# A change to a kernel

A Trainium2 kernel in raw Bass. Each change is traced through the code before it is run; then its result is given, and at the end why.

## The inputs

From the reference program:

~~~python
D_MODEL = 1024
BATCH = 1
SEQ = 1024
DEPTH = 2
DEC_BATCH = 8
DEC_SEQ = 8
PAST_LEN = 8192
PAGE_SIZE = 128
HEAD_DIM = 64
A_WIDTH = D_MODEL // 4
B_WIDTH = D_MODEL // 2
C_WIDTH = D_MODEL - A_WIDTH - B_WIDTH
A_HEADS = A_WIDTH // HEAD_DIM
B_HEADS = B_WIDTH // HEAD_DIM
B_KV_HEADS = B_HEADS // 2
C_HEADS = C_WIDTH // HEAD_DIM
MIX_WIDTH = A_WIDTH + B_WIDTH + C_WIDTH
IDX_HEADS = 8
IDX_DIM = 64
TOPK_MAX = 256
Q_BLOCK = 128
ROT_DIM = HEAD_DIM // 4
ROPE_THETA = 500000.0
MLSTM_CHUNK = 64
DECAY_LORA = 64
AAA_LORA = 64
GATE_LORA = 128
RWKV_LN_EPS = 64e-5
NORM_EPS = 1e-6
D_FF = ((8 * D_MODEL + 767) // 768) * 256
A_SPLITS = (A_WIDTH, A_WIDTH, A_WIDTH, A_WIDTH, 2 * A_HEADS)
B_SPLITS = (B_WIDTH, B_KV_HEADS * HEAD_DIM, B_KV_HEADS * HEAD_DIM,
            IDX_HEADS * IDX_DIM, IDX_DIM, IDX_HEADS)
C_SPLITS = (C_WIDTH, C_WIDTH, C_WIDTH, DECAY_LORA, AAA_LORA, GATE_LORA)
A_PROJ = sum(A_SPLITS)
B_PROJ = sum(B_SPLITS)
C_PROJ = sum(C_SPLITS)
~~~

The reference program's inputs, by name, type and shape:

~~~text
x_prompt: float32 [1, 1024, 1024]
x_sample: float32 [8, 8, 1024]
cache_k: float32 [2, 640, 128, 4, 64]
cache_v: float32 [2, 640, 128, 4, 64]
cache_idx_k: float32 [2, 640, 128, 64]
state_mlstm_C: float32 [2, 8, 4, 64, 64]
state_mlstm_n: float32 [2, 8, 4, 64]
state_mlstm_m: float32 [2, 8, 4]
state_rwkv_shift: float32 [2, 8, 1024]
state_rwkv_S: float32 [2, 8, 4, 64, 64]
page_table: int32 [8, 64]
norm_mix: float32 [2, 1024]
w_in: float32 [2, 1024, 3664]
mlstm_gate_b: float32 [2, 8]
mlstm_norm: float32 [2, 256]
rwkv_mu: float32 [2, 1024]
rwkv_w0: float32 [2, 256]
rwkv_w2: float32 [2, 64, 256]
rwkv_a0: float32 [2, 256]
rwkv_a2: float32 [2, 64, 256]
rwkv_g2: float32 [2, 128, 256]
rwkv_k_k: float32 [2, 256]
rwkv_k_a: float32 [2, 256]
rwkv_r_k: float32 [2, 4, 64]
rwkv_ln_w: float32 [2, 256]
rwkv_ln_b: float32 [2, 256]
w_out: float32 [2, 1024, 1024]
norm_ffn: float32 [2, 1024]
w_gate: float32 [2, 1024, 2816]
w_up: float32 [2, 1024, 2816]
w_down: float32 [2, 2816, 1024]
norm_final: float32 [1024]
~~~

## The kernel

This version passes the check below. Parts that the changes do not touch are left out, as marked.

~~~python
from contextlib import ExitStack
import math
import numpy as np
import concourse.bass as bass
from concourse import mybir
F32 = mybir.dt.float32
U32 = mybir.dt.uint32
I32 = mybir.dt.int32
ALU = mybir.AluOpType
ACT = mybir.ActivationFunctionType
AX = mybir.AxisListType.X
P = 128
# ... lines 13 to 22 left out
HD = 64
# ... lines 24 to 64 left out
    def sem(self, name):
        s = self.nc.alloc_semaphore(name=f"{name}_{self.nc.next_id()}")
        self.sems.append(s)
        return s
# ... lines 69 to 78 left out
    def __init__(self, eng, sem, base=0):
        self.eng, self.sem, self.base, self.n = eng, sem, base, 0
# ... lines 81 to 105 left out
def stage_front(nc, l, io, sc, const):
# ... lines 107 to 132 left out
    with Stage(nc) as st:
# ... lines 134 to 179 left out
        (g_loaded, ws_loaded, angles, sumsq, root, normed, xT_psum, nT_ready, chunk_done, chunk_out, rotated, turned, turned_out, chain_s, fixed) = (st.sem(n) for n in (
# ... lines 181 to 190 left out
        with nc.Block() as block:
# ... lines 192 to 413 left out
            def _(act):
# ... lines 415 to 421 left out
                def turn_in(o):
                    t = ORDER[o]
                    act.wait_ge(xT_psum, 2 * o + 2)
                    act.activation(nT[:, 4:8, t * P:(t + 1) * P], pt[1][:, :, :], ACT.Copy).then_inc(nT_ready, 1)
                def evict(u):
# ... lines 427 to 432 left out
                    act.activation(pr[u % PR][:, 0:cw], pp[u % 2][:, 0:cw], ACT.Copy).then_inc(chunk_out, 1)
# ... lines 434 to 442 left out
                def copy_kt(J):
# ... lines 444 to 446 left out
                    act.activation(kt[J % 2][HD:P, :, :], pt[1][0:HD, :, :], ACT.Copy).then_inc(kt_r, 1)
# ... lines 448 to 471 left out
            def _(dve):
                chain = Chain(dve, chain_s)
# ... lines 474 to 636 left out
def stage_mlstm(nc, l, io, sc, const):
    H1 = HD + 1
    CHAINED = 21
    def group(seqs, W, tiles, row0, tag):
        G, L = seqs, W // seqs
        with Stage(nc) as st:
# ... lines 643 to 734 left out
            def body(i):
                S_ = st.sem
# ... lines 737 to 740 left out
                kw_r, st_p, chain_s, ms_r, rt_r, og_e, y_r = S_("kw_ready"), S_("state_psum"), S_("dve_chain"), S_("ms"), S_("root"), S_("og_exp"), S_("y_ready")
# ... lines 742 to 745 left out
                    def at(sem, n):
                        return next((m for s_, m in added if s_ is sem), 1) * t + n
# ... lines 748 to 751 left out
                with nc.Block() as block:
                    @block.sync
                    def _(sp):
# ... lines 755 to 758 left out
                        for t in range(T):
                            sp.wait_ge(y_r, t + 2)
# ... lines 761 to 766 left out
                    def _(pe):
                        def tile(t, b_):
                            at, a = counts(t), a_s[b_]
                            pe.wait_ge(y_r, t + 1)
# ... lines 771 to 824 left out
                    def _(act):
                        def tile(t, b_):
                            at, a = counts(t), a_s[b_]
                            act.wait_ge(y_r, t + 1)
                            act.wait_ge(qk_p, at(qk_p, 1))
                            act.activation(qk[:, :, :], pq[:, :, 0:W], ACT.Copy).then_inc(qk_r, 1)
# ... lines 831 to 846 left out
                    def _(dve):
                        def tile(t, b_):
                            at, a = counts(t), a_s[b_]
                            chain = Chain(dve, chain_s, CHAINED * t)
# ... lines 851 to 932 left out
                            dve.tensor_tensor(yo[b_][0:W, :], og[0:W, 1, :], h[0:W, :, :].rearrange("p h d -> p (h d)"), ALU.mult).then_inc(y_r, 1)
                            assert T == 1 or chain.n == CHAINED
                        dve.memset(yo[0][:, :], 0.0).then_inc(y_r, 1)
# ... lines 936 to 975 left out
def stage_rwkv(nc, l, io, sc, const):
    CHAINED = 30
    def group(seqs, W, tiles, row0, tag):
        G = seqs
        C = CHUNK if G == 1 else DT
        NC = W // C
        NG = 1 if G == 1 else G
        levels = int(math.log2(C))
        m_strict, m_incl = (STRICT64, INCL64) if G == 1 else (STRICT8, INCL8)
        with Stage(nc) as st:
# ... lines 986 to 1004 left out
            dc = st.sb("chunk_decay", [HD, CH, NC])
# ... lines 1006 to 1016 left out
            Y = st.sb("Yl", [P, CH, W])
            Mn = st.sb("Mn", [P, CH, W])
            U = st.sb("U", [P, CH, HD])
            Wv = st.sb("Wv", [P, CH, HD])
            GT = st.sb("GT", [HD, CH, W])
# ... lines 1022 to 1030 left out
            def hw(t, W_=W):
                return t[0:W_, 0:CH * W].rearrange("p (h t) -> p h t", h=CH)
            def hv(t, n=W):
                return t[0:n, 0:CH * HD].rearrange("p (h v) -> p h v", h=CH)
# ... lines 1035 to 1040 left out
            with nc.Block() as block:
# ... lines 1042 to 1056 left out
                def _(dve):
# ... lines 1058 to 1060 left out
                    else:
                        dve.memset(gm[:, :, :, :, :], 0.0).then_inc(copied, 1)
                        for bb in range(G):
                            dve.wait_ge(turned, bb + 1)
                            dve.tensor_copy(ST[:, :, bb, :], hv(bk[bb % 2], HD)).then_inc(copied, 1)
# ... lines 1066 to 1077 left out
            def body(i):
                S_ = st.sem
                shifted, lora_in, lora_p, lora_T, lora_o, g_out = (S_(n) for n in ("shifted", "lora_in", "lora_T_psum", "lora_T", "lora_out", "g_out"))
                z_r, sig_r, ld_r, cum_p, ce_r, exp_r, dc_p, dc_r = (S_(n) for n in ("z_ready", "sig_ready", "ld_ready", "cum_psum", "cum_excl", "exp_ready", "dc_psum", "dc_ready"))
                ss_r, nrm_r, til_r, tT_p, tT_r, prod, prod_r = (S_(n) for n in ("ss", "norm", "tilde", "tilde_T_psum", "tilde_T", "product", "product_out"))
                Mn_r, Y_p, Y_r, X_p, X_r = (S_(n) for n in ("level_mask", "Y_psum", "Y_ready", "X_psum", "X_ready"))
                U_p, U_r, W_p, W_r, sa_p, sa_r, S_p, S_r, y_p = (S_(n) for n in ("U_psum", "U_ready", "W_psum", "W_ready", "sa_psum", "sa_ready", "S_psum", "S_ready", "y_psum"))
                var_r, std_r, y_r, chain_s, msk_r = (S_(n) for n in ("var", "std", "y_ready", "dve_chain", "masked"))
                x_loaded, stored = ([st.sem(f"{n}{b}") for b in range(2)] for n in ("x_loaded", "stored"))
                added = ((lora_o, 2), (til_r, 4), (tT_p, 4), (tT_r, 4), (prod, 5), (prod_r, 5), (Mn_r, levels - 1), (Y_p, levels - 1), (Y_r, levels - 1),
                         (X_p, 2 * levels - 3), (X_r, 2 * levels - 1), (W_p, 2), (W_r, 2), (sa_p, NC), (sa_r, NC), (S_p, NC), (S_r, NC))
                def counts(t):
                    def at(sem, n):
                        return next((m for s_, m in added if s_ is sem), 1) * t + n
# ... lines 1092 to 1095 left out
                with nc.Block() as block:
                    @block.sync
                    def _(sp):
# ... lines 1099 to 1103 left out
                        for t in range(T):
                            sp.wait_ge(y_r, t + 2)
# ... lines 1106 to 1110 left out
                    def _(act):
                        def tile(t, b):
                            at, x = counts(t), xs[b]
                            act.wait_ge(y_r, t + 1)
                            act.wait_ge(shifted, at(shifted, 1))
                            act.activation(lg[:, 0, 0:HD], x[:, 3 * CW:3 * CW + HD], ACT.Tanh)
                            act.activation(lg[:, 0, HD:P], x[:, 3 * CW + HD:3 * CW + P], ACT.Copy)
                            act.activation(lg[:, 1, :], x[:, 3 * CW + P:C_PROJ], ACT.Sigmoid).then_inc(lora_in, 1)
                            act.wait_ge(lora_p, at(lora_p, 1))
                            act.activation(lT[:, :, :], bk[0][:, 0:2 * W].rearrange("p (a t) -> p a t", a=2), ACT.Copy).then_inc(lora_T, 1)
                            act.wait_ge(lora_o, at(lora_o, 2))
                            act.activation(gg[0:W, :], bk[2][0:W, 0:CW], ACT.Copy).then_inc(g_out, 1)
# ... lines 1123 to 1131 left out
                            act.activation(dc[:, :, :], bk[4][0:HD, 0:CH * NC].rearrange("p (h c) -> p h c", h=CH), ACT.Exp).then_inc(dc_r, 1)
                            for n, b_ in enumerate((5, 6, 7, 0)):
                                act.wait_ge(tT_p, at(tT_p, n + 1))
                                act.activation(tT[:, n, :, :], hw(bk[b_], HD), ACT.Copy).then_inc(tT_r, 1)
                            act.wait_ge(var_r, at(var_r, 1))
                            act.activation(sm[0:W, 5, :], sm[0:W, 4, :], ACT.Sqrt, bias=const["lneps"][0:W, 0:1], scale=1.0 / HD).then_inc(std_r, 1)
                        each_tile(act, tile)
                    @block.tensor
                    def _(pe):
                        def tile(t, b):
                            at, x = counts(t), xs[b]
                            pe.wait_ge(y_r, t + 1)
# ... lines 1144 to 1152 left out
                            which = masks[0:W, CHUNK_OF if G == 1 else SEQ_OF, 0:NC]
                            for hh in range(CH):
                                ins = pe.matmul(bk[4][0:HD, hh * NC:(hh + 1) * NC], ld[0:W, hh * HD:(hh + 1) * HD], which, start=True, stop=True)
# ... lines 1156 to 1167 left out
                            for j in range(1, levels):
                                pe.wait_ge(X_r, at(X_r, 2 * j))
                                pe.wait_ge(Mn_r, at(Mn_r, j))
                                for hh in range(CH):
                                    ins = pe.matmul(bk[7][0:W, hh * W:(hh + 1) * W], Mn[0:W, hh, :], X[0:W, hh, :], start=True, stop=True)
                                ins.then_inc(Y_p, 1)
                                pe.wait_ge(Y_r, at(Y_r, j))
                                if j == 1:
                                    pe.wait_ge(dc_r, at(dc_r, 1))
                                if j < levels - 1:
                                    for hh in range(CH):
                                        ins = pe.matmul(bk[0][0:W, hh * W:(hh + 1) * W], XT[0:W, hh, :], Y[0:W, hh, :], start=True, stop=True)
                                    ins.then_inc(X_p, 1)
                                for hh in range(CH):
                                    ins = pe.matmul(bk[4][0:W, hh * W:(hh + 1) * W], Y[0:W, hh, :], XT[0:W, hh, :], start=True, stop=True)
                                ins.then_inc(X_p, 1)
                            pe.wait_ge(prod_r, at(prod_r, 5))
# ... lines 1185 to 1187 left out
                            ins.then_inc(U_p, 1)
                            pe.wait_ge(X_r, at(X_r, 2 * levels - 1))
                            for hh in range(CH):
                                ins = pe.matmul(bk[3][0:HD, hh * W:(hh + 1) * W], til[0:W, 0, hh * HD:(hh + 1) * HD], XT[0:W, hh, :], start=True, stop=True)
                            ins.then_inc(W_p, 1)
                            pe.wait_ge(U_r, at(U_r, 1))
                            for hh in range(CH):
                                ins = pe.matmul(bk[2][0:W, hh * HD:(hh + 1) * HD], XT[0:W, hh, :], U[0:W, hh, :], start=True, stop=True)
                            ins.then_inc(W_p, 1)
                            pe.wait_ge(W_r, at(W_r, 2))
                            if G == 1:
                                for c in range(NC):
                                    cs = slice(c * C, (c + 1) * C)
                                    if c:
                                        pe.wait_ge(S_r, at(S_r, c))
                                    for hh in range(CH):
                                        ins = pe.matmul(bk[5][cs, hh * HD:(hh + 1) * HD], GT[:, hh, cs], ST[:, hh, 0, :], start=True, stop=True)
                                    ins.then_inc(sa_p, 1)
                                    for hh in range(CH):
                                        pe.matmul(bk[6][cs, hh * HD:(hh + 1) * HD], tT[:, 3, hh, cs], ST[:, hh, 0, :], start=True, stop=True)
                                    pe.wait_ge(sa_r, at(sa_r, c + 1))
# ... lines 1209 to 1212 left out
                                    ins.then_inc(S_p, 1)
                            else:
# ... lines 1215 to 1218 left out
                                ins.then_inc(sa_p, 1)
# ... lines 1220 to 1222 left out
                                pe.wait_ge(sa_r, at(sa_r, 1))
# ... lines 1224 to 1228 left out
                                ins.then_inc(S_p, 1)
# ... lines 1230 to 1232 left out
                            ins.then_inc(y_p, 1)
                        each_tile(pe, tile)
                    @block.vector
                    def _(dve):
                        def tile(t, b):
                            at, x = counts(t), xs[b]
                            chain = Chain(dve, chain_s, CHAINED * t)
# ... lines 1240 to 1272 left out
                            chain(dve.tensor_copy(LT[R_, :, :], hw(bk[1])))
                            dve.tensor_tensor(Mn[R_, :, :], LT[R_, :, :], mask4(LEVEL_ST + 1), ALU.mult).then_inc(Mn_r, 1)
                            chain(dve.tensor_tensor(XT[R_, :, :], LT[R_, :, :], mask4(LEVEL_ST), ALU.mult))
                            idb = ident[0:W, 0:W].unsqueeze(1).to_broadcast([W, CH, W])
                            dve.tensor_tensor(XT[R_, :, :], XT[R_, :, :], idb, ALU.add).then_inc(X_r, 1)
                            dve.wait_ge(prod, at(prod, 2))
                            chain(dve.tensor_tensor(X[R_, :, :], hw(bk[2]), mask4(LEVEL_TS), ALU.mult))
                            dve.tensor_tensor(X[R_, :, :], X[R_, :, :], idb, ALU.add).then_inc(X_r, 1)
                            for j in range(1, levels):
                                if j == 1:
                                    for n, (b_, mk) in enumerate(((3, m_strict), (5, m_incl), (6, m_incl))):
                                        dve.wait_ge(prod, at(prod, 3 + n))
                                        ins = dve.tensor_tensor(MT[R_, n, :, :], hw(bk[b_]), mask4(mk), ALU.mult)
                                        ins.then_inc(prod_r, 1 if n < 2 else 3)
                                dve.wait_ge(Y_p, at(Y_p, j))
                                dve.tensor_copy(Y[R_, :, :], hw(bk[7])).then_inc(Y_r, 1)
                                if j < levels - 1:
                                    dve.tensor_tensor(Mn[R_, :, :], LT[R_, :, :], mask4(LEVEL_ST + j + 1), ALU.mult).then_inc(Mn_r, 1)
                                    dve.wait_ge(X_p, at(X_p, 2 * j))
                                    dve.tensor_tensor(X[R_, :, :], hw(bk[0]), X[R_, :, :], ALU.add).then_inc(X_r, 1)
                                else:
                                    dve.wait_ge(X_p, at(X_p, 2 * j - 1))
                                dve.tensor_tensor(XT[R_, :, :], hw(bk[4]), XT[R_, :, :], ALU.add).then_inc(X_r, 1)
                            dve.wait_ge(U_p, at(U_p, 1))
                            dve.tensor_copy(U[R_, :, :], hv(bk[1])).then_inc(U_r, 1)
                            dve.wait_ge(W_p, at(W_p, 1))
                            dve.tensor_copy(GT[:, :, :], hw(bk[3], HD)).then_inc(W_r, 1)
                            dve.wait_ge(W_p, at(W_p, 2))
                            dve.tensor_copy(Wv[R_, :, :], hv(bk[2])).then_inc(W_r, 1)
                            dve.wait_ge(W_r, at(W_r, 2))
                            if G == 1:
                                for c in range(NC):
                                    cs = slice(c * C, (c + 1) * C)
                                    dve.wait_ge(sa_p, at(sa_p, c + 1))
                                    dve.tensor_tensor(sa[cs, :, :], bk[5][cs, 0:CW].rearrange("p (h v) -> p h v", h=CH), Wv[cs, :, :], ALU.add).then_inc(sa_r, 1)
                                    dve.wait_ge(S_p, at(S_p, c + 1))
                                    chain(dve.tensor_tensor(ST[:, :, 0, :], hv(bk[7], HD), ST[:, :, 0, :], ALU.add))
                                    dve.tensor_tensor(ST[:, :, 0, :], ST[:, :, 0, :], dc[:, :, c:c + 1].to_broadcast([HD, CH, HD]), ALU.mult).then_inc(S_r, 1)
                            else:
                                for k, src in enumerate((GT, tT[:, 3])):
# ... lines 1313 to 1317 left out
                                dve.wait_ge(sa_p, at(sa_p, 1))
                                dve.tensor_tensor(sa[R_, :, :], hv(bk[5]), Wv[R_, :, :], ALU.add).then_inc(sa_r, 1)
                                dve.wait_ge(sa_r, at(sa_r, 1))
# ... lines 1321 to 1324 left out
                                dve.wait_ge(S_p, at(S_p, 1))
# ... lines 1326 to 1328 left out
                            dve.wait_ge(y_p, at(y_p, 1))
                            chain(dve.tensor_copy(y[R_, :, :], hv(bk[6])))
                            chain(dve.tensor_tensor(y[R_, :, :], hv(bk[0]), y[R_, :, :], ALU.add))
# ... lines 1332 to 1336 left out
                            dve.tensor_reduce(sm[R_, 4, :], yq[R_, :, :], AX, ALU.add).then_inc(var_r, 1)
                            dve.wait_ge(std_r, at(std_r, 1))
# ... lines 1339 to 1345 left out
                            dve.tensor_tensor(yo[b][R_, :, :], y[R_, :, :], h4(gg[R_, :]), ALU.mult).then_inc(y_r, 1)
                            assert T == 1 or chain.n == CHAINED
                        dve.memset(yo[0][:, :, :], 0.0).then_inc(y_r, 1)
# ... lines 1349 to 1357 left out
            stored = st.sem("stored")
            with nc.Block() as block:
                @block.tensor
                def _(pe):
                    for bb in range(NG):
                        if bb >= 2:
                            pe.wait_ge(copied, bb - 1)
                        for k in range(CH):
                            ins = pe.transpose(bk[bb % 2][0:HD, k * HD:(k + 1) * HD], ST[:, k, bb, :], ident[0:HD, 0:HD])
                        ins.then_inc(turned, 1)
                @block.vector
                def _(dve):
                    for bb in range(NG):
                        dve.wait_ge(turned, bb + 1)
                        dve.tensor_copy(nat[:, bb, :, :], hv(bk[bb % 2], HD)).then_inc(copied, 1)
                @block.sync
                def _(sp):
                    sp.wait_ge(copied, NG)
                    for bb in range(NG):
                        sp.dma_start(layer(io[tag + "_rwkv_S"], l)[bb].rearrange("h v k -> v h k"), nat[:, bb]).then_inc(stored, 16)
                    sp.wait_ge(stored, 16 * NG)
    group(DB, NS, 1, SEQ, "s")
def interleave(*costs):
    done = [0.0] * len(costs)
    at = [0] * len(costs)
    total = [sum(c) for c in costs]
    order = []
    while any(n < len(c) for n, c in zip(at, costs)):
        w = min((w for w in range(len(costs)) if at[w] < len(costs[w])), key=lambda w: done[w] / total[w])
        done[w] += costs[w][at[w]]
        at[w] += 1
        order.append(w)
    return order
def walk(order, *strands):
    for w in order:
        next(strands[w])
    for s in strands:
        assert next(s, None) is None
# ... lines 1396 to 1402 stand in the diff
    wa2 = st.sb("wa2", [P, 2 * CW])
    g2 = st.sb("g2", [P, CW])
    ST = st.sb("ST", [HD, CH, HD])
    nat = st.sb("S_natural", [HD, CH, HD])
    xs = [st.sb(f"pc_tile{b}", [P, C_PROJ]) for b in range(2)]
    pvs = [st.sb(f"prev_tile{b}", [P, C_PROJ]) for b in range(2)]
    yo = [st.sb(f"y_out{b}", [P, CH, HD]) for b in range(2)]
    dl = st.sb("delta", [P, C_PROJ])
    lg = st.sb("lora_in", [P, 2, P])
    lT = st.sb("lora_T", [P, 2, W])
    sg = st.sb("sig", [P, 2, CW])
    zz = st.sb("z", [P, 2 * CW])
    ld = st.sb("log_decay", [P, CW])
    gg = st.sb("g_gate", [P, CW])
    ex = st.sb("expo", [P, 3, CW])
    ce = st.sb("cum_excl", [P, CW])
    dc = st.sb("chunk_decay", [HD, CH, NC])
    kk = st.sb("kk", [P, CW])
    tt = st.sb("tmp", [P, CW])
    ck = st.sb("k_new", [P, CW])
    sm = st.sb("small", [P, 10, CH])
    bon = st.sb("bonus", [P, CH])
    til = st.sb("tilde", [P, 4, CW])
    tT = st.sb("tilde_T", [HD, 4, CH, W])
    LT = st.sb("LT", [P, CH, W])
    MT = st.sb("M_T", [P, 3, CH, W])
    X = st.sb("X", [P, CH, W])
    XT = st.sb("XT", [P, CH, W])
    Y = st.sb("Yl", [P, CH, W])
    Mn = st.sb("Mn", [P, CH, W])
    U = st.sb("U", [P, CH, HD])
    Wv = st.sb("Wv", [P, CH, HD])
    GT = st.sb("GT", [HD, CH, W])
    sa = st.sb("sa", [P, CH, HD])
    y = st.sb("y", [P, CH, HD])
    yq = st.sb("y_sq", [P, CH, HD])
    ident, masks = const["ident"], const["masks"]
# ... lines 1440 to 1447 stand in the diff
    added = ((lora_o, 2), (til_r, 4), (tT_p, 4), (tT_r, 4), (prod, 5), (prod_r, 3), (Mn_r, levels - 1), (Y_p, levels - 1), (Y_r, levels - 1),
             (X_p, 2 * levels - 3), (X_r, 2 * levels - 1), (W_p, 2), (W_r, 2), (sa_p, NC), (sa_r, NC), (S_p, NC), (S_r, NC))
    def counts(t):
        def at(sem, n):
            return next((m for s_, m in added if s_ is sem), 1) * t + n
        return at
    def hw(t, n=P):
        return t[0:n, 0:CH * W].rearrange("p (h t) -> p h t", h=CH)
    def hv(t, n=P):
        return t[0:n, 0:CH * HD].rearrange("p (h v) -> p h v", h=CH)
    def mask4(k):
        return masks[:, k:k + 1, :].to_broadcast([P, CH, W])
    def sync(sp):
        def load(t):
            b = t % 2
            sp.dma_start(xs[b][:, :], sc["pc"][t * P:(t + 1) * P, :]).then_inc(x_loaded[b], 16)
            sp.dma_start(pvs[b][:, :], sc["prev"][t * P:(t + 1) * P, :]).then_inc(x_loaded[b], 16)
        one = lambda n: layer(io[n], l)[0, :] if len(io[n].shape) == 2 else layer(io[n], l).rearrange("a b -> (a b)")
        load(0)
        for dst, src in ((vec["mu"][:, :], "rwkv_mu"), (vec["wa0"][:, 0:CW], "rwkv_w0"), (vec["wa0"][:, CW:2 * CW], "rwkv_a0"),
                         (vec["k_k"][:, :], "rwkv_k_k"), (vec["k_a"][:, :], "rwkv_k_a"), (vec["r_k"][:, :], "rwkv_r_k"),
                         (vec["ln_w"][:, :], "rwkv_ln_w"), (vec["ln_b"][:, :], "rwkv_ln_b")):
            sp.dma_start(dst, all_rows(one(src))).then_inc(loaded, 16)
        sp.dma_start(g2[:, :], layer(io["rwkv_g2"], l)).then_inc(loaded, 16)
        sp.wait_ge(zeroed, 1)
        sp.dma_start(wa2[0:HD, 0:CW], layer(io["rwkv_w2"], l)).then_inc(loaded, 16)
        sp.dma_start(wa2[HD:P, CW:2 * CW], layer(io["rwkv_a2"], l)).then_inc(loaded, 16)
        load(1)
        for t in range(NT):
            for k in range(STEPS):
                if k == 2 and t:
                    sp.wait_ge(y_r, t)
                    sp.dma_start(sc["y"][(t - 1) * P:t * P, AW + BW:D], yo[(t - 1) % 2][:, :, :].rearrange("p h d -> p (h d)")).then_inc(stored[(t - 1) % 2], 16)
                    if t + 1 < NT:
                        load(t + 1)
                yield
        sp.wait_ge(y_r, NT)
        sp.dma_start(sc["y"][(NT - 1) * P:NT * P, AW + BW:D], yo[(NT - 1) % 2][:, :, :].rearrange("p h d -> p (h d)")).then_inc(stored[(NT - 1) % 2], 16)
        sp.wait_ge(S_nat, 1)
        sp.dma_start(layer(io["p_rwkv_S"], l)[0].rearrange("h v k -> v h k"), nat[:, :, :]).then_inc(S_stored, 16)
        sp.wait_ge(S_stored, 16)
        for b in range(2):
            sp.wait_ge(stored[b], 8 * NT)
        yield
    def scalar(act):
        for t in range(NT):
            at, x = counts(t), xs[t % 2]
            act.wait_ge(y_r, t)
            act.wait_ge(shifted, at(shifted, 1))
            act.activation(lg[:, 0, 0:HD], x[:, 3 * CW:3 * CW + HD], ACT.Tanh)
            act.activation(lg[:, 0, HD:P], x[:, 3 * CW + HD:3 * CW + P], ACT.Copy)
            act.activation(lg[:, 1, :], x[:, 3 * CW + P:C_PROJ], ACT.Sigmoid).then_inc(lora_in, 1)
            yield
            act.wait_ge(lora_p, at(lora_p, 1))
            act.activation(lT[:, :, :], bk[0][:, 0:2 * W].rearrange("p (a t) -> p a t", a=2), ACT.Copy).then_inc(lora_T, 1)
            yield
            act.wait_ge(z_r, at(z_r, 1))
            act.activation(sg[:, :, :].rearrange("p a n -> p (a n)"), zz[:, :], ACT.Sigmoid).then_inc(sig_r, 1)
            act.wait_ge(lora_o, at(lora_o, 2))
            act.activation(gg[:, :], bk[2][:, 0:CW], ACT.Copy).then_inc(g_out, 1)
            act.wait_ge(ss_r, at(ss_r, 1))
            act.activation(sm[:, 1, :], sm[:, 0, :], ACT.Sqrt).then_inc(nrm_r, 1)
            yield
            yield
            act.wait_ge(ce_r, at(ce_r, 1))
            act.activation(ex[:, 0, :], bk[3][:, 0:CW], ACT.Exp)
            act.activation(ex[:, 1, :], bk[3][:, 0:CW], ACT.Exp, scale=-1.0)
            act.activation(ex[:, 2, :], ce[:, :], ACT.Exp).then_inc(exp_r, 1)
            act.wait_ge(dc_p, at(dc_p, 1))
            act.activation(dc[:, :, :], bk[0][0:HD, 0:CH * NC].rearrange("p (h c) -> p h c", h=CH), ACT.Exp).then_inc(dc_r, 1)
            yield
            for n, b_ in enumerate((1, 2, 3, 0)):
                act.wait_ge(tT_p, at(tT_p, n + 1))
# ... lines 1521 to 1528 stand in the diff
            yield
            yield
        yield
    def tensor(pe):
        def each(out, lhs, rhs):
            for hh in range(CH):
                ins = pe.matmul(out(hh), lhs(hh), rhs(hh), start=True, stop=True)
            return ins
        for t in range(NT):
            at, x = counts(t), xs[t % 2]
            cols = lambda b_, n=P: lambda hh: bk[b_][0:n, hh * W:(hh + 1) * W]
            vals = lambda b_, n=P: lambda hh: bk[b_][0:n, hh * HD:(hh + 1) * HD]
            V = lambda hh: x[:, 2 * CW + hh * HD:2 * CW + (hh + 1) * HD]
            pe.wait_ge(y_r, t)
            pe.wait_ge(lora_in, at(lora_in, 1))
            for n in range(2):
                ins = pe.transpose(bk[0][:, n * W:(n + 1) * W], lg[:, n, :], ident[:, :])
            ins.then_inc(lora_p, 1)
            yield
            if t == 0:
                pe.wait_ge(loaded, 16 * N_LOADED)
            pe.wait_ge(lora_T, at(lora_T, 1))
            pe.matmul(bk[1][:, :], lT[:, 0, :], wa2[:, :], start=True, stop=True).then_inc(lora_o, 1)
            pe.matmul(bk[2][:, 0:CW], lT[:, 1, :], g2[:, :], start=True, stop=True).then_inc(lora_o, 1)
            yield
            yield
            pe.wait_ge(ld_r, at(ld_r, 1))
            pe.matmul(bk[3][:, 0:CW], masks[:, INCL64, :], ld[:, :], start=True, stop=True).then_inc(cum_p, 1)
            each(lambda hh: bk[0][0:HD, hh * NC:(hh + 1) * NC], lambda hh: ld[:, hh * HD:(hh + 1) * HD], lambda hh: masks[:, CHUNK_OF, 0:NC]).then_inc(dc_p, 1)
            yield
            yield
            for n, b_ in enumerate((1, 2, 3, 0)):
                pe.wait_ge(til_r, at(til_r, n + 1))
                if n == 1:
                    pe.wait_ge(g_out, at(g_out, 1))
                elif n == 3:
                    pe.wait_ge(dc_r, at(dc_r, 1))
                for hh in range(CH):
                    ins = pe.transpose(bk[b_][0:HD, hh * W:(hh + 1) * W], til[:, n, hh * HD:(hh + 1) * HD], ident[:, :])
                ins.then_inc(tT_p, 1)
                if n % 2:
                    yield
            pe.wait_ge(tT_r, at(tT_r, 4))
            for n, (b_, a_, c_) in enumerate(((1, 1, 0), (2, 0, 1), (3, 2, 0), (0, 1, 3), (1, 2, 3))):
                if n == 4:
                    pe.wait_ge(Mn_r, at(Mn_r, 1))
                each(cols(b_), lambda hh: tT[:, a_, hh, :], lambda hh: tT[:, c_, hh, :]).then_inc(prod, 1)
                if n in (1, 3, 4):
                    yield
            for j in range(1, levels):
                pe.wait_ge(X_r, at(X_r, 2 * j))
                pe.wait_ge(Mn_r, at(Mn_r, j))
                each(cols(2), lambda hh: Mn[:, hh, :], lambda hh: X[:, hh, :]).then_inc(Y_p, 1)
                yield
                pe.wait_ge(Y_r, at(Y_r, j))
                if j < levels - 1:
                    each(cols(3), lambda hh: XT[:, hh, :], lambda hh: Y[:, hh, :]).then_inc(X_p, 1)
                each(cols(0), lambda hh: Y[:, hh, :], lambda hh: XT[:, hh, :]).then_inc(X_p, 1)
                yield
            pe.wait_ge(prod_r, at(prod_r, 3))
            each(vals(1), lambda hh: MT[:, 0, hh, :], V).then_inc(U_p, 1)
            pe.wait_ge(X_r, at(X_r, 2 * levels - 1))
            each(cols(3, HD), lambda hh: til[:, 0, hh * HD:(hh + 1) * HD], lambda hh: XT[:, hh, :]).then_inc(W_p, 1)
            yield
            pe.wait_ge(U_r, at(U_r, 1))
            each(vals(2), lambda hh: XT[:, hh, :], lambda hh: U[:, hh, :]).then_inc(W_p, 1)
            yield
            pe.wait_ge(W_r, at(W_r, 2))
            for c in range(NC):
                cs = slice(c * C, (c + 1) * C)
                if c or t:
                    pe.wait_ge(S_r, at(S_r, c))
                each(lambda hh: bk[1][cs, hh * HD:(hh + 1) * HD], lambda hh: GT[:, hh, cs], lambda hh: ST[:, hh, :]).then_inc(sa_p, 1)
                each(lambda hh: bk[0][cs, hh * HD:(hh + 1) * HD], lambda hh: tT[:, 3, hh, cs], lambda hh: ST[:, hh, :])
                yield
                pe.wait_ge(sa_r, at(sa_r, c + 1))
                for hh in range(CH):
                    pe.matmul(bk[3][0:HD, hh * HD:(hh + 1) * HD], til[cs, 1, hh * HD:(hh + 1) * HD], sa[cs, hh, :], start=True, stop=False)
                    ins = pe.matmul(bk[3][0:HD, hh * HD:(hh + 1) * HD], til[cs, 2, hh * HD:(hh + 1) * HD], x[cs, 2 * CW + hh * HD:2 * CW + (hh + 1) * HD], start=False, stop=True)
                ins.then_inc(S_p, 1)
                yield
            for hh in range(CH):
                pe.matmul(bk[2][:, hh * HD:(hh + 1) * HD], MT[:, 1, hh, :], sa[:, hh, :], start=True, stop=False)
                ins = pe.matmul(bk[2][:, hh * HD:(hh + 1) * HD], MT[:, 2, hh, :], V(hh), start=False, stop=True)
            ins.then_inc(y_p, 1)
            yield
            yield
            yield
            yield
        pe.wait_ge(S_r, NC * NT)
        pe.wait_ge(y_r, NT)
        for k in range(CH):
            ins = pe.transpose(bk[0][0:HD, k * HD:(k + 1) * HD], ST[:, k, :], ident[0:HD, 0:HD])
        ins.then_inc(S_turned, 1)
        yield
    def vector(dve):
# ... lines 1625 to 1631 left out
        for t in range(NT):
            at, b, x = counts(t), t % 2, xs[t % 2]
            chain = Chain(dve, chain_s, CHAINED * t)
# ... lines 1635 to 1645 left out
            dve.tensor_tensor(zz[:, :], bk[1][:, :], vec["wa0"][:, :], ALU.add).then_inc(z_r, 1)
            yield
            dve.wait_ge(sig_r, at(sig_r, 1))
            dve.tensor_scalar(ld[:, :], sg[:, 0, :], -math.exp(-0.5), None, ALU.mult).then_inc(ld_r, 1)
            dve.wait_ge(nrm_r, at(nrm_r, 1))
            chain(dve.tensor_scalar(sm[:, 2, :], sm[:, 1, :], 1e-12, None, ALU.max))
            chain(dve.reciprocal(sm[:, 3, :], sm[:, 2, :]))
            chain(dve.tensor_tensor(h4(kk[:, :]), h4(kk[:, :]), bc(sm[:, 3, :]), ALU.mult))
            yield
            dve.wait_ge(ld_r, at(ld_r, 1))
            dve.wait_ge(cum_p, at(cum_p, 1))
            dve.tensor_tensor(ce[:, :], bk[3][:, 0:CW], ld[:, :], ALU.subtract).then_inc(ce_r, 1)
            chain(dve.scalar_tensor_tensor(out=tt[:, :], in0=sg[:, 1, :], scalar=-1.0, in1=vec["k_a"][:, :], op0=ALU.add, op1=ALU.mult))
            chain(dve.scalar_tensor_tensor(out=ck[:, :], in0=tt[:, :], scalar=1.0, in1=x[:, CW:2 * CW], op0=ALU.add, op1=ALU.mult))
            chain(dve.tensor_tensor(zz[:, 0:CW], kk[:, :], sg[:, 1, :], ALU.mult))
            yield
            dve.wait_ge(exp_r, at(exp_r, 1))
            dve.scalar_tensor_tensor(out=til[:, 0, :], in0=kk[:, :], scalar=-1.0, in1=ex[:, 2, :], op0=ALU.mult, op1=ALU.mult).then_inc(til_r, 1)
            dve.tensor_tensor(til[:, 1, :], zz[:, 0:CW], ex[:, 1, :], ALU.mult).then_inc(til_r, 1)
            yield
            dve.tensor_tensor(til[:, 2, :], ck[:, :], ex[:, 1, :], ALU.mult).then_inc(til_r, 1)
            dve.tensor_tensor(til[:, 3, :], x[:, 0:CW], ex[:, 0, :], ALU.mult).then_inc(til_r, 1)
            yield
            dve.wait_ge(prod, at(prod, 1))
            chain(dve.tensor_copy(LT[:, :, :], hw(bk[1])))
            dve.tensor_tensor(Mn[:, :, :], LT[:, :, :], mask4(LEVEL_ST + 1), ALU.mult).then_inc(Mn_r, 1)
            chain(dve.tensor_tensor(XT[:, :, :], LT[:, :, :], mask4(LEVEL_ST), ALU.mult))
            dve.tensor_tensor(XT[:, :, :], XT[:, :, :], idb, ALU.add).then_inc(X_r, 1)
            yield
            dve.wait_ge(prod, at(prod, 2))
            chain(dve.tensor_tensor(X[:, :, :], hw(bk[2]), mask4(LEVEL_TS), ALU.mult))
            dve.tensor_tensor(X[:, :, :], X[:, :, :], idb, ALU.add).then_inc(X_r, 1)
            yield
            for n, (b_, mk) in enumerate(((3, STRICT64), (0, INCL64))):
                dve.wait_ge(prod, at(prod, 3 + n))
                dve.tensor_tensor(MT[:, n, :, :], hw(bk[b_]), mask4(mk), ALU.mult).then_inc(prod_r, 1)
            yield
            for j in range(1, levels):
                if j == 1:
# ... lines 1685 to 1691 stand in the diff
                if j < levels - 1:
                    dve.wait_ge(X_p, at(X_p, 2 * j - 1))
                    dve.tensor_tensor(X[:, :, :], hw(bk[3]), X[:, :, :], ALU.add).then_inc(X_r, 1)
                    dve.wait_ge(X_p, at(X_p, 2 * j))
                else:
# ... lines 1697 to 1709 stand in the diff
            yield
            dve.wait_ge(W_r, at(W_r, 2))
            for c in range(NC):
                cs = slice(c * C, (c + 1) * C)
                dve.wait_ge(sa_p, at(sa_p, c + 1))
                dve.tensor_tensor(sa[cs, :, :], bk[1][cs, 0:CW].rearrange("p (h v) -> p h v", h=CH), Wv[cs, :, :], ALU.add).then_inc(sa_r, 1)
                yield
                dve.wait_ge(S_p, at(S_p, c + 1))
                chain(dve.tensor_tensor(ST[:, :, :], hv(bk[3], HD), ST[:, :, :], ALU.add))
                dve.tensor_tensor(ST[:, :, :], ST[:, :, :], dc[:, :, c:c + 1].to_broadcast([HD, CH, HD]), ALU.mult).then_inc(S_r, 1)
# ... lines 1720 to 1726 stand in the diff
            chain(dve.tensor_scalar(sm[:, 7, :], sm[:, 6, :], -1.0 / HD, None, ALU.mult))
            chain(dve.tensor_tensor(y[:, :, :], y[:, :, :], bc(sm[:, 7, :]), ALU.add))
            yield
            chain(dve.tensor_tensor(dl[:, 0:CW].rearrange("p (h d) -> p h d", d=HD), y[:, :, :], y[:, :, :], ALU.mult))
            dve.tensor_reduce(sm[:, 4, :], h4(dl[:, 0:CW]), AX, ALU.add).then_inc(var_r, 1)
            yield
            dve.wait_ge(std_r, at(std_r, 1))
            chain(dve.reciprocal(sm[:, 8, :], sm[:, 5, :]))
            chain(dve.tensor_tensor(y[:, :, :], y[:, :, :], bc(sm[:, 8, :]), ALU.mult))
            chain(dve.tensor_tensor(y[:, :, :], y[:, :, :], h4(vec["ln_w"][:, :]), ALU.mult))
            chain(dve.tensor_tensor(y[:, :, :], y[:, :, :], h4(vec["ln_b"][:, :]), ALU.add))
            chain(dve.tensor_tensor(y[:, :, :], y[:, :, :], yq[:, :, :], ALU.add))
            dve.wait_ge(g_out, at(g_out, 1))
            if t >= 2:
                dve.wait_ge(stored[b], 16 * (t // 2))
            dve.tensor_tensor(yo[b][:, :, :], y[:, :, :], h4(gg[:, :]), ALU.mult).then_inc(y_r, 1)
            assert chain.n == CHAINED, chain.n
            yield
        dve.wait_ge(S_turned, 1)
        dve.tensor_copy(nat[:, :, :], hv(bk[0], HD)).then_inc(S_nat, 1)
        yield
    tile = [4.0, 2.0, 2.0, 2.0, 3.0, 2.0, 2.0, 3.5, 2.5, 2.5] + [2.5, 3.0] * (levels - 1) + [2.5, 2.5] + [2.0, 2.5] * NC + [2.5, 2.0, 2.0, 3.0]
    assert len(tile) == STEPS
    return tile * NT + [2.0], sync, scalar, tensor, vector
def dsa_strand(nc, st, l, io, sc, const, bk):
    FIRST = TOPK // P
    TOPPED = list(range(FIRST, NT))
    NTOP = len(TOPPED)
    BITS = 31
    width = lambda i: (i + 1) * P
    off = {i: sum(width(j) for j in TOPPED if j < i) for i in TOPPED}
    ALL = sum(width(i) for i in TOPPED)
    STRUCK = -3e38
    def seen(i):
        return [(c, min(512, width(i) - c)) for c in range(0, width(i), 512)]
    IDX = [(i, h) for i in TOPPED for h in range(IH)]
    HEADS = [(i, h) for i in range(NT) for h in range(BH)]
    LAG = 4
# ... lines 1765 to 1791 left out
    loaded, k_loaded, idx_p, idx_r, idx_used, s_p, s_r, mx_r, p_r, pt_p, pt_r, o_p, o_r, chain_s = (st.sem(n) for n in (
# ... lines 1793 to 1878 left out
    def scalar(act):
# ... lines 1880 to 1893 left out
        def turned(H, m):
# ... lines 1895 to 1900 left out
            act.activation(pT[H % 2][:, c0:c0 + cw], pt[:, 0:cw], ACT.Copy).then_inc(pt_r, 1)
# ... lines 1902 to 1919 left out
    def vector(dve):
        chain = Chain(dve, chain_s)
# ... lines 1922 to 2028 left out
        bk = [st.ps(f"bank{n}", [P, 512]) for n in range(8)]
# ... lines 2030 to 2049 left out
def stage_sample_attend(nc, l, io, sc, const):
# ... lines 2051 to 2061 left out
    with Stage(nc) as st:
# ... lines 2063 to 2086 left out
        S = [st.sb(f"S{b}", [P, NKEY]) for b in range(2)]
# ... lines 2088 to 2101 left out
        (loaded, t_loaded, zeroed, turned_c, parted, pick_r, found_p, found_u, k_ready, bias_p, q_r, kt_p, kt_r, qk, mx_r, e_r, pT_p, pd_r, v_used, o_p, y_r, chain_s) = (st.sem(n) for n in (
# ... lines 2103 to 2109 left out
        with nc.Block() as block:
            @block.sync
            def _(sp):
# ... lines 2113 to 2120 left out
                for g in range(QGROUPS):
                    sp.wait_ge(y_r, g + 1)
# ... lines 2123 to 2143 left out
            def _(pe):
# ... lines 2145 to 2181 left out
                def values(g):
# ... lines 2183 to 2189 left out
                    if g:
                        pe.wait_ge(y_r, g)
# ... lines 2192 to 2213 left out
            def _(act):
                def turn_in(g, q):
# ... lines 2216 to 2219 left out
                    act.activation(kt[n % 2][:, :, :], pt[n % 2][:, :, :], ACT.Copy).then_inc(kt_r, 1)
# ... lines 2221 to 2230 left out
            def _(dve):
                chain = Chain(dve, chain_s)
# ... lines 2233 to 2284 left out
                def finish(g):
# ... lines 2286 to 2292 left out
                    dve.tensor_scalar(o[b][:, :], osum[:, :], mx[b][:, 3:4], None, ALU.mult).then_inc(y_r, 1)
# ... lines 2294 to 2319 left out
def stage_mix_out(nc, l, io, sc, const, nT):
    with Stage(nc) as st:
# ... lines 2322 to 2331 left out
        w_loaded, g_loaded, yT_psum, yT_ready, mixed, x_new, sumsq, root, chain_s, normed, nT_psum, nT_ready, stored = (st.sem(n) for n in (
            "w_loaded", "g_loaded", "yT_psum", "yT_ready", "mixed", "x_new", "sumsq", "root", "dve_chain", "normed", "nT_psum", "nT_ready", "stored"))
        y_loaded, x_loaded = ([st.sem(f"{n}{t}") for t in range(TILES)] for n in ("y_loaded", "x_loaded"))
        with nc.Block() as block:
# ... lines 2336 to 2384 left out
            def _(act):
                def turn_in(t):
# ... lines 2387 to 2389 left out
                    act.activation(yT[t % 2][:, 4:8, :], pt[1][:, :, :], ACT.Copy).then_inc(yT_ready, 1)
# ... lines 2391 to 2395 left out
                def turn_out(t):
                    act.wait_ge(nT_psum, 2 * t + 2)
                    act.activation(nT[:, 4:8, t * P:(t + 1) * P], pt[3][:, :, :], ACT.Copy).then_inc(nT_ready, 1)
# ... lines 2399 to 2408 left out
            def _(dve):
                chain = Chain(dve, chain_s)
# ... lines 2411 to 2443 left out
FF_COLS = ((0, 512), (512, 512), (1024, 128))
def ffn_up(nc, l, io, sc, const, nT, w_down, wd_loaded):
    NC = len(FF_COLS)
    with Stage(nc) as st:
# ... lines 2448 to 2452 left out
        pg = [st.ps(f"pg{i}", [P, 512]) for i in range(NC)]
        pu = [st.ps(f"pu{i}", [P, 512]) for i in range(NC)]
        w_loaded = [st.sem(f"w_loaded{b}") for b in range(2)]
        gate_done, up_done, exped, gate_out, used, chain_s = (st.sem(n) for n in (
            "gate_done", "up_done", "exped", "gate_out", "used", "dve_chain"))
        stored = [st.sem(f"stored{b}") for b in range(2)]
        with nc.Block() as block:
            @block.sync
            def _(sp):
# ... lines 2462 to 2464 left out
                def store(b, f):
                    sp.wait_ge(used, NC * f + NC * (b + 2))
# ... lines 2467 to 2481 left out
            def _(pe):
                with pe.Fori(0, FT - 1, 2) as f:
                    for b in range(2):
                        pe.wait_ge(w_loaded[b], 16 * f + 32)
                        for n, (c0, cw) in enumerate(FF_COLS):
                            pe.wait_ge(used, NC * f + NC * b + n + 1)
# ... lines 2488 to 2492 left out
            def _(act):
                with act.Fori(0, FT - 1, 2) as f:
                    for m in range(2 * NC):
                        c0, cw = FF_COLS[m % NC]
                        act.wait_ge(gate_done, NC * f + m + 1)
                        act.wait_ge(used, NC * f + m + 2)
                        act.activation(e[m % 2][:, 0:cw], pg[m % NC][:, 0:cw], ACT.Exp, scale=-1.0).then_inc(exped, 1)
                        act.activation(gate[m % 2][:, 0:cw], pg[m % NC][:, 0:cw], ACT.Copy).then_inc(gate_out, 1)
            @block.vector
            def _(dve):
                dve.memset(sg[0][:, 0:1], 0.0).then_inc(used, NC)
                with dve.Fori(0, FT - 1, 2) as f:
                    chain = Chain(dve, chain_s, 9 * f)
                    for m in range(2 * NC):
                        c0, cw = FF_COLS[m % NC]
                        dve.wait_ge(exped, NC * f + m + 1)
                        chain(dve.tensor_scalar(sg[m % 2][:, 0:cw], e[m % 2][:, 0:cw], 1.0, None, ALU.add))
                        chain(dve.reciprocal(e[m % 2][:, 0:cw], sg[m % 2][:, 0:cw]))
                        dve.wait_ge(gate_out, NC * f + m + 1)
                        chain(dve.tensor_tensor(sg[m % 2][:, 0:cw], gate[m % 2][:, 0:cw], e[m % 2][:, 0:cw], ALU.mult))
                        dve.wait_ge(up_done, NC * f + m + 1)
                        dve.tensor_tensor(h[m // NC][:, c0:c0 + cw], pu[m % NC][:, 0:cw], sg[m % 2][:, 0:cw], ALU.mult).then_inc(used, 1)
# ... lines 2515 to 2578 left out
def stage_final(nc, io, sc, const):
    with Stage(nc) as st:
# ... lines 2581 to 2584 left out
        g_loaded, sumsq, root, chain_s, normed, stored = (st.sem(n) for n in ("g_loaded", "sumsq", "root", "dve_chain", "normed", "stored"))
        x_loaded = [st.sem(f"x_loaded{t}") for t in range(TILES)]
        with nc.Block() as block:
# ... lines 2588 to 2605 left out
            def _(dve):
                chain = Chain(dve, chain_s)
# ... lines 2608 to 2753 left out
~~~

## The check

Each version is built for the chip and then run in the instruction-level simulator with its race detector on. The run must end, and the outputs must be finite and agree with the reference within bounds. A version can fail by a data race, a semaphore race, a deadlock, NaN or inf, wrong values, a read of memory that it has not written, or a refusal by the build. The simulator fills memory that was never written with NaN and refuses most reads of bytes that still belong to an earlier tile.

## Change 1, to the kernel above

~~~diff
--- before.py
+++ after.py
@@ -1396,7 +1396,7 @@
 def rwkv_strand(nc, st, l, io, sc, const, bk):
     W, C, NC, levels = P, CHUNK, P // CHUNK, 6
     STEPS = 10 + 2 * (levels - 1) + 2 + 2 * NC + 1 + 3
-    CHAINED = 30
+    CHAINED = 29
     vec = {}
     for name, n in (("mu", C_PROJ), ("wa0", 2 * CW), ("k_k", CW), ("k_a", CW), ("r_k", CW), ("ln_w", CW), ("ln_b", CW)):
         vec[name] = st.sb("v_" + name, [P, n])
@@ -1440,8 +1440,8 @@
     (loaded, zeroed, shifted, lora_in, lora_p, lora_T, lora_o, g_out, z_r, sig_r, ld_r, cum_p, ce_r, exp_r, dc_p, dc_r, ss_r, nrm_r, til_r, tT_p, tT_r, prod, prod_r) = (st.sem(n) for n in (
         "rw_loaded", "rw_zeroed", "shifted", "lora_in", "lora_T_psum", "lora_T", "lora_out", "g_out", "z_ready", "sig_ready", "ld_ready", "cum_psum", "cum_excl", "exp_ready", "dc_psum", "dc_ready",
         "ss", "norm", "tilde", "tilde_T_psum", "tilde_T", "product", "product_out"))
-    (Mn_r, Y_p, Y_r, X_p, X_r, U_p, U_r, W_p, W_r, sa_p, sa_r, S_p, S_r, y_p, var_r, std_r, y_r, chain_s, S_turned, S_nat, S_stored) = (st.sem(n) for n in (
-        "level_mask", "Y_psum", "Y_ready", "X_psum", "X_ready", "U_psum", "U_ready", "W_psum", "W_ready", "sa_psum", "sa_ready", "S_psum", "S_ready", "y_psum", "var", "std", "rw_y_ready", "rw_dve_chain",
+    (Mn_r, Y_p, Y_r, X_p, X_r, U_p, U_r, W_p, W_r, sa_p, sa_r, S_p, S_r, y_p, y0_r, var_r, std_r, y_r, chain_s, S_turned, S_nat, S_stored) = (st.sem(n) for n in (
+        "level_mask", "Y_psum", "Y_ready", "X_psum", "X_ready", "U_psum", "U_ready", "W_psum", "W_ready", "sa_psum", "sa_ready", "S_psum", "S_ready", "y_psum", "y_copied", "var", "std", "rw_y_ready", "rw_dve_chain",
         "S_turned", "S_natural", "S_stored"))
     x_loaded, stored = ([st.sem(f"rw_{n}{b}") for b in range(2)] for n in ("x_loaded", "stored"))
     N_LOADED = 11
@@ -1521,8 +1521,26 @@
                 act.activation(tT[:, n, :, :], hw(bk[b_], HD), ACT.Copy).then_inc(tT_r, 1)
                 if n % 2:
                     yield
-            for k in range(3 + 2 * (levels - 1) + 2 + 2 * NC + 1):
+            for k in range(3):
                 yield
+            for j in range(1, levels):
+                act.wait_ge(Y_p, at(Y_p, j))
+                act.activation(Y[:, :, :], hw(bk[2]), ACT.Copy).then_inc(Y_r, 1)
+                yield
+                yield
+            act.wait_ge(U_p, at(U_p, 1))
+            act.activation(U[:, :, :], hv(bk[1]), ACT.Copy).then_inc(U_r, 1)
+            act.wait_ge(W_p, at(W_p, 1))
+            act.activation(GT[:, :, :], hw(bk[3], HD), ACT.Copy).then_inc(W_r, 1)
+            yield
+            act.wait_ge(W_p, at(W_p, 2))
+            act.activation(Wv[:, :, :], hv(bk[2]), ACT.Copy).then_inc(W_r, 1)
+            yield
+            for k in range(2 * NC):
+                yield
+            act.wait_ge(S_p, at(S_p, NC))
+            act.activation(y[:, :, :], hv(bk[0]), ACT.Copy).then_inc(y0_r, 1)
+            yield
             yield
             act.wait_ge(var_r, at(var_r, 1))
             act.activation(sm[:, 5, :], sm[:, 4, :], ACT.Sqrt, bias=const["lneps"][:, 0:1], scale=1.0 / HD).then_inc(std_r, 1)
@@ -1685,7 +1703,6 @@
                     dve.wait_ge(prod, at(prod, 5))
                     dve.tensor_tensor(MT[:, 2, :, :], hw(bk[1]), mask4(INCL64), ALU.mult).then_inc(prod_r, 1)
                 dve.wait_ge(Y_p, at(Y_p, j))
-                dve.tensor_copy(Y[:, :, :], hw(bk[2])).then_inc(Y_r, 1)
                 if j < levels - 1:
                     dve.tensor_tensor(Mn[:, :, :], LT[:, :, :], mask4(LEVEL_ST + j + 1), ALU.mult).then_inc(Mn_r, 1)
                 yield
@@ -1697,13 +1714,7 @@
                     dve.wait_ge(X_p, at(X_p, 2 * j - 1))
                 dve.tensor_tensor(XT[:, :, :], hw(bk[0]), XT[:, :, :], ALU.add).then_inc(X_r, 1)
                 yield
-            dve.wait_ge(U_p, at(U_p, 1))
-            dve.tensor_copy(U[:, :, :], hv(bk[1])).then_inc(U_r, 1)
-            dve.wait_ge(W_p, at(W_p, 1))
-            dve.tensor_copy(GT[:, :, :], hw(bk[3], HD)).then_inc(W_r, 1)
-            yield
-            dve.wait_ge(W_p, at(W_p, 2))
-            dve.tensor_copy(Wv[:, :, :], hv(bk[2])).then_inc(W_r, 1)
+            yield
             chain(dve.tensor_tensor(tt[:, :], x[:, 0:CW], ck[:, :], ALU.mult))
             chain(dve.tensor_tensor(tt[:, :], tt[:, :], vec["r_k"][:, :], ALU.mult))
             chain(dve.tensor_reduce(bon[:, :], h4(tt[:, :]), AX, ALU.add))
@@ -1720,7 +1731,7 @@
                 yield
             chain(dve.tensor_tensor(yq[:, :, :], h4(x[:, 2 * CW:3 * CW]), bc(bon[:, :]), ALU.mult))
             dve.wait_ge(y_p, at(y_p, 1))
-            chain(dve.tensor_copy(y[:, :, :], hv(bk[0])))
+            dve.wait_ge(y0_r, at(y0_r, 1))
             chain(dve.tensor_tensor(y[:, :, :], hv(bk[2]), y[:, :, :], ALU.add))
             yield
             chain(dve.tensor_reduce(sm[:, 6, :], y[:, :, :], AX, ALU.add))
~~~

### Trace

1. The diff, hunk by hunk.
- `CHAINED` goes from 30 to 29.
- A new semaphore `y0_r` ("y_copied") is added.
- In `scalar`, one run of yields becomes: five copies of `bk[2]` to `Y` (`Y_r`), `bk[1]` to `U` (`U_r`), `bk[3]` to `GT` and `bk[2]` to `Wv` (`W_r`), and `bk[0]` to `y` (`y0_r`).
- In `vector`, the `Y` copy goes.
- In `vector`, the copies to `U`, `GT` and `Wv` go, together with the waits on `U_p`, W_p 1 and W_p 2.
- In `vector`, the chained `y` copy becomes a wait on `y0_r`.

2. Counts. One `chain(...)` call disappears, so 30 - 1 = 29 matches the assertion. The unpack has 21 targets before and 22 after; the name list gains "y_copied" in the same place, between "y_psum" and "var". `y0_r` is not in `added`, so `at(y0_r, 1)` is t + 1, with one increment per tile. This agrees.

3. Yields. With levels = 6 and NC = 2, the old scalar loop gave 3 + 10 + 2 + 4 + 1 = 20. The new one gives 3, then 5 * 2, then 1 + 1, then 4, then 1: 20. In `vector` the yield between the `GT` and `Wv` copies is kept as a bare `yield`. STEPS = 10 + 10 + 2 + 4 + 1 + 3 = 30 still holds.

4. Can the new ACT waits deadlock? Numbering steps from 0, PE's first Y product is in step 10, and ACT waits for it in its step 10. PE needs `Y_r` in step 11. `U_p` and W_p 1 come from PE step 20, and ACT reads them in step 20. W_p 2 is step 21 on both. `S_p` for c = 1 is PE step 25, and ACT waits in step 26. Every wait points to the same or an earlier step, with no cycle between engines inside a step.

5. Operand legality. ACT reads fp32 PSUM and writes SBUF, which is allowed. The shapes are those of the removed copies.

6. Round j of the doubling loop, `Y` itself. PE increments `Y_p` after its product into bank 2. ACT waits `at(Y_p, j)`, copies and increments `Y_r`; PE waits `at(Y_r, j)` before reading `Y`. The overwrite of `Y` in round j + 1 follows Y_p j + 1, whose matmul is behind the round j readers of `Y` on PE, where matmuls complete in program order. Bank 2 is rewritten by PE only after it has passed the wait on Y_r j. The `Y` and bank 2 accesses are ordered.

7. What else did the old `Y_r` carry? It came from DVE, behind everything DVE had issued earlier. Just before, on tile 0, DVE runs `for n, (b_, mk) in enumerate(((3, STRICT64), (0, INCL64)))` with `tensor_tensor(MT[:, n, :, :], hw(bk[b_]), ...)`, incrementing `prod_r`. These read banks 3 and 0. Then come the `MT[:, 2]` read of bank 1 and, formerly, the `Y` copy.

8. Question: does PE now rewrite banks 3 and 0 before those reads finish? PE at tile 0, j = 1: `pe.wait_ge(X_r, 2)`, `pe.wait_ge(Mn_r, 1)`, product into bank 2, `pe.wait_ge(Y_r, 1)`, then `each(cols(3), XT, Y)` into bank 3 and `each(cols(0), Y, XT)` into bank 0.
- X_r 2 comes from `dve.tensor_tensor(X..., idb, ALU.add)`, which DVE issues before both MT reads.
- Mn_r 1 is earlier still.
- Y_r 1 is now ACT's, after Y_p 1 only. ACT's copy has no wait of its own on DVE.
- `prod_r` is awaited by PE only after the loop: `pe.wait_ge(prod_r, at(prod_r, 3))`.

So, on the printed lines, none of the waits that PE passes before its writes of banks 3 and 0 follows DVE's MT reads.

9. The overlap with numbers. Once X_r reaches 2 and prod reaches 5, PE needs only its four products plus one ACT copy of 512 columns to reach bank 3. In the same time DVE must read bank 3 (512 fp32 columns) and then bank 0, and it may be held by other work in its queue, since the selection strand is interleaved there. The Trainium skill's PSUM page says that a TensorE write and a VectorE read of one bank and quadrant at once is a collision, and that nothing arbitrates. If PE is earlier, `MT[:, 0]` takes the XT*Y product instead of product 3. Whether a wait of the left-out selection strand happens to close the gap cannot be seen; such a wait would have to fall between steps 10 and 11 on PE and be fed by DVE after step 9, for all eight tiles.

10. Later rounds. For j = 2, X_r 4 comes from DVE's `XT` add, which is behind its reads of banks 3 and 0 and all the MT reads. Round 5 likewise waits X_r 10. Only j = 1 of each tile is exposed. Bank 1 (`MT[:, 2]`) is rewritten by the U product only after prod_r 3, so it is safe.

11. `U`, `GT`, `Wv`. The U product writes bank 1, ACT copies it, and PE waits `U_r` before reading `U`. Bank 3 gets the GT product after X_r 11, which follows DVE's last bank 3 read. Bank 2 gets the Wv product after Y_r 5. The state loop starts behind W_r 2, whose two increments are both ACT's in FIFO order. DVE keeps `dve.wait_ge(W_r, at(W_r, 2))` before reading `Wv`. These close.

12. `y`. PE's bank 0 matmuls for c = 1 are ahead of the S_p 2 matmul, so ACT's read after S_p 2 sees all of bank 0. DVE waits `y0_r` and then adds in place. The next tile's transposes into bank 0 wait on `y_r` of this tile, which follows the y0_r wait. The old `y` contents were last used before the previous `y_r`, which ACT awaited at the start of the tile. The removed chained copy needs no replacement, since `y0_r` covers the write.

13. Weighing. The counts, steps and new copies hold. The fault is the order lost when `Y_r` left DVE: PE's first-round writes of banks 3 and 0 no longer follow DVE's `MT[:, 0]` and `MT[:, 1]` reads. No printed line orders the pair, and it recurs on each of the eight tiles. Wrong values could follow from it, but the race detector should meet the unordered pair first. The forecast is a data race.

Verdict before the run: it fails with a data race (chance of passing: 8 in 100).

### Result

The version failed with a data race.

~~~text
PsumBankConflict: PSUM bank conflict (core 0): PE WRITE(bank3_7536) and the earlier DVE READ(bank3_7536) both use PSUM bank 3, partitions 0-31, and nothing orders them: the earlier instruction is DVE instruction #1329 and engine PE is only synchronized with DVE instructions through #1323.
Prior Instruction I-11884 : DVE TensorTensor wait:S[product_7608]>=8 out=[dt.float32@M_T_7576_set:[[1536, 128], [1, 512]]] in=[dt.float32@bank3_7536_set:[[512, 128], [1, 512]], dt.float32@c_masks_set+256:[[4096, 128], [0, 4], [1, 128]]] op=AluOpType.mult  update:S[product_out_7609]++1
Current Instruction I-9209 :  PE Matmult wait:S[Y_ready_7612]>=6 out=[dt.float32@bank3_7536_set:[[512, 128], [1, 128]]] in=[dt.float32@Yl_7579_set:[[512, 128], [1, 128]], dt.float32@XT_7578_set:[[512, 128], [1, 128]]] start_tensor_calc=True stop_tensor_calc=True tile_size=(128, 128) tile_position=(0, 0) 
~~~

## Trying a fix

Step 8 found this fault. The DVE read waits for product 5 + 3 = 8, so it is `MT[:, 0]` of tile 1; PE's write waits for Y_ready 5 + 1 = 6, round 1. PE needs `prod_r` 2 of that tile before banks 3 and 0.

~~~diff
--- before.py
+++ after.py
@@ -1601,4 +1601,6 @@
                 pe.wait_ge(Y_r, at(Y_r, j))
                 if j < levels - 1:
+                    if j == 1:
+                        pe.wait_ge(prod_r, at(prod_r, 2))
                     each(cols(3), lambda hh: XT[:, hh, :], lambda hh: Y[:, hh, :]).then_inc(X_p, 1)
                 each(cols(0), lambda hh: Y[:, hh, :], lambda hh: XT[:, hh, :]).then_inc(X_p, 1)
~~~

The second `prod_r` increment follows both DVE reads, so the wait orders the round-1 writes of banks 3 and 0 behind them. PE waits in step 11 for DVE's step 9, which closes no cycle. The third increment is ordered after the two counted ones on DVE, and no count changes. The moved copies of `U`, `GT`, `Wv` and `y` close on recount; an unseen fault in left-out lines is the main remaining risk. Chance of passing: 93 in 100.

The patched version passed the check.

The pass confirms the order of banks 3 and 0 and showed no deadlock or second fault; the patched version was not run on a chip. The patch cures the fault and leaves the moved copies on ScalarE. It orders slightly more than bank 3 needs: that write needs only the first `prod_r` increment of the tile, yet it now waits for the bank 0 read as well. The bank 0 write behind it does need the second increment.

## Why change 1 failed

The deciding rule is on the Trainium skill's PSUM page: a TensorE write and a VectorE read on one bank and quadrant must be kept apart. By that page an overlap on a chip raises a hardware error and mostly gives wrong read data. Before the change VectorE's own `Y` copy raised `Y_r` behind both `MT` reads, so the wait on `Y_r` protected banks 3 and 0 too.

The trace in hindsight. The forecast was right. Step 8 decided it, by following which engine now raises `Y_r` and finding no other printed wait after the MT reads. Step 13 says "it recurs on each of the eight tiles"; the run reported it first in the second tile, so for tile 0 the claim is not shown. Step 9 left open whether the left-out selection strand orders the pair; the result settles that it does not in the second tile. Step 9 also placed such a wait too narrowly. It could stand anywhere on PE after the product 4 of step 8 and before the bank 3 write of step 11, and it could reach DVE's reads through another engine. The bank 0 pair was not named, the run having stopped at bank 3; the wait in the patched version covers it too.

To carry over. When a PSUM copy and its semaphore increment move to another engine, list the earlier reads and writes on the old engine that the increment also covered. For each one that conflicts with a later access behind the wait, check that something else still orders the two.
